# A change to a kernel

A Trainium2 kernel in raw Bass. Each change is traced through the code before it is run; then its result is given, and at the end why.

## The inputs

From the reference program:

~~~python
D_MODEL = 1024
BATCH = 1
SEQ = 256
DEPTH = 1
N_META = 16
ATTN_HEADS = 4
ATTN_HEAD_DIM = 64
ATTN_VALUE_DIM = 2 * ATTN_HEAD_DIM
ATTN_WIDTH = ATTN_HEADS * ATTN_VALUE_DIM
CONV_WIDTH = D_MODEL - ATTN_WIDTH
CONV_K = 3
MIX_WIDTH = ATTN_WIDTH + CONV_WIDTH
IN_PROJ_WIDTH = 3 * ATTN_WIDTH + 3 * CONV_WIDTH
N_EXPERTS = 16
EC_CAPACITY_FACTOR = 2
D_FF_EXPERT = 2 * D_MODEL
ROPE_THETA = 10000.0
Q_BLOCK = 128
NORM_EPS = 1e-6
N_BRANCHES = 4
BRANCH_WIDTH = 512
D_FF = 4 * D_MODEL
DN_HEADS = 4
DN_HEAD_DIM = 128
DN_CONV = 4
DN_CHUNK = 64
MLA_HEADS = 4
MLA_Q_RANK = 256
MLA_KV_RANK = 128
MLA_NOPE = 128
MLA_ROPE = 64
MLA_V = 128
MLA_QK_DIM = MLA_NOPE + MLA_ROPE
SG_GROUPS = 4
SG_GROUP_DIM = 128
SG_CHUNK = 128
FOX_HEADS = 4
FOX_HEAD_DIM = 128
D_IN = sum(IN_SPLITS)
_drawn_inputs = setup_inputs
def setup_inputs(seed=0):
    out = dict(first_inputs(seed))
    for name, value in second_inputs(seed + 1).items():
        if name != "x":
            out[name + "_2"] = value
    return out
def setup_inputs(seed=0):
    import zlib
    import numpy as np
    out = dict(_drawn_inputs(seed))
    spreads = {}
    factors = {'lambda_q1': 8.0,
     'attn_subln_g': 3.729,
     'ffn_norm_g': 3.964,
     'mla_q_norm_g_2': 6.351,
     'mla_kv_norm_g_2': 3.432,
     'mla_qk_q_g_2': 6.075,
     'mla_qk_k_g_2': 6.016,
     'fox_q_norm_g_2': 4.181,
     'fox_k_norm_g_2': 4.613,
     'dn_out_norm_g_2': 3.466,
     'sg_v_norm_g_2': 4.938,
     'sg_b_s_2': 3.411}
    for name, (base, spread) in spreads.items():
        noise = np.random.default_rng([zlib.crc32(name.encode()), seed]).standard_normal(out[name].shape)
        drawn = base * np.exp(spread * noise) if base else spread * noise
        out[name] = __import__('jax').numpy.asarray(drawn.astype(out[name].dtype))
    for name, factor in factors.items():
        out[name] = (out[name] * factor).astype(out[name].dtype)
    return out
~~~

## The kernel

This version passes the check below. Parts that the changes do not touch are left out, as marked.

~~~python
from contextlib import ExitStack
from itertools import cycle
import numpy as np
import concourse.bass as bass
from concourse import mybir
F32 = mybir.dt.float32
F32R = mybir.dt.float32r
I32 = mybir.dt.int32
ALU = mybir.AluOpType
ACT = mybir.ActivationFunctionType
AX = mybir.AxisListType.X
P = 128
D = 1024
L = 272
NM = 16
# ... lines 16 to 23 left out
K_TRIC, K_TRI, K_ONE, K_BLK, K_SEL, K_LEV, K_MB, K_INV = 0, 128, 256, 384, 512, 768, 1536, 1792
# ... lines 25 to 45 left out
P_QKV, P_NAT, P_GATE, P_BRANCH, P_OUT, P_FF1, P_FF2, P_END = 0, 12, 40, 72, 88, 96, 128, 160
# ... lines 47 to 89 left out
    def mark(self, name, *event, by=1):
        self.count[name] = self.count.get(name, 0) + by
        if not self.final:
            assert event not in self.value, event
        self.value[event] = (name, self.count[name])
        return self.sem(name), by
    def at(self, *event):
        if not self.final:
            return None, 0
        name, n = self.value[event]
        return self.sem(name), n
    def now(self, name):
        return self.sem(name), self.count.get(name, 0)
# ... lines 103 to 105 left out
    def wait_ge(self, sem, value):
        if sem is not None and self.reached.get(sem.name, 0) < value:
            self.e.wait_ge(sem, value)
            self.reached[sem.name] = value
class Rehearsal:
    def then_inc(self, sem, by):
        return self
    def take(self, *args, **kw):
        return self
    matmul = transpose = activation = copy = mul = tensor_tensor = tensor_scalar = take
    scalar_tensor_tensor = tensor_reduce = tensor_copy = reciprocal = memset = max = match_replace = take
    tensor_tensor_scan = dma_start = take
    def wait_ge(self, sem, value):
        return self
# ... lines 120 to 125 left out
        before, self.held[bank] = self.held.get(bank), tile
        self.where[tile] = bank
        return before
    def of(self, *tile):
        return self.where.get(tile, 0)
def bc(ap, axis, n):
    a = ap.unsqueeze(axis)
    shape = list(a.shape)
    shape[axis] = n
    return a.broadcast_to(shape)
class Memory:
    def __init__(self, nc):
# ... lines 138 to 175 left out
        self.g8, self.lf, self.beta = small2(4), small2(4), small2(4)
        self.ea = small(4)
        self.GC, self.eg, self.ed, self.egl, self.bg = small(40), small(8), small(8), small(16), small(8)
        self.n8 = [small(8), small(8)]
# ... lines 180 to 186 left out
        at = [ring0]
# ... lines 188 to 195 left out
        at[0] = ring0 + 2048 * (WH_SLOT + 2)
# ... lines 197 to 208 left out
        at[0] = mix0
        self.qraw, self.t1, self.t2 = take("qraw", 2 * L, 2), take("t1", 2 * L, 2), take("t2", 2 * L, 2)
        at[0] = ar0
# ... lines 212 to 223 left out
        at[0] = ar0
        self.XG = take("XG", 8 * 576, 8)
        self.S = sb("S", at[0], 2 * NE * CAP, F32R).rearrange("p (a b c) -> p a b c", a=2, b=NE)
        at[0] += 2 * NE * CAP
        self.GA, self.GT = take("GA", 256, 2), take("GT", 256, 2)
        at[0] = ar0 + 6272
# ... lines 230 to 235 left out
        hi = sb("XNhi", xn0, 2048, F32R).rearrange("p (t c) -> p t c", t=2)
        lo = [sb("XNlo0", xn0 + 2048, 1024, F32R), sb("XNlo1", hx + 2048, 1024, F32R)]
        self.XNp = [[hi[:, ti, :] for ti in range(2)], lo]
        at[0] = ring0
# ... lines 240 to 250 left out
        at[0] = raw0 + 1024 * RAW
        KW = take("KW", NK2 + NW2)
        self.KW, self.KT, self.VW = KW, KW[:, 0:NK2], KW[:, NK2:NK2 + NW2]
        at[0] = ring0 + 2048 * WP_SLOT
# ... lines 255 to 257 left out
        self.BTf = take("BT", 4096)
# ... lines 259 to 270 left out
        R1, R4, BTf = self.R1, self.R4, self.BTf
        def heads(v):
            return v.rearrange("p (h c) -> p h c", h=4)
        def eights(v):
            return v.rearrange("p (r c) -> p r c", r=8)
        self.XB = NN[:, 0:2048].rearrange("p (t c) -> p t c", t=2)
        hu = sb("hu", big0 + 4096, 4096, F32R).rearrange("p (q k c) -> p q k c", q=2, k=8)
        self.hTu = [hu[:, q] for q in range(2)]
        self.tmp = BTf[:, 0:2048].rearrange("p (k c) -> p k c", k=8)
        self.QT = R1[:, 0:3072].rearrange("p (m c) -> p m c", m=12)
        self.cb = R4[:, 0:EARLY * 259].rearrange("p (a c) -> p a c", a=EARLY)
        self.cc = R4[:, 1600:1600 + EARLY * 256].rearrange("p (a c) -> p a c", a=EARLY)
        self.SU = SUV[:, 0:1024].rearrange("p (t c) -> p t c", t=2)
        self.SV = SUV[:, 1024:2048].rearrange("p (t c) -> p t c", t=2)
        self.F = Ff.rearrange("p (q t c) -> p q t c", q=3, t=2)
        self.N = NN.rearrange("p (t m c) -> p t m c", t=2, m=12)
        self.KD = KDT[:, 0:1024].rearrange("p (t h d) -> p t h d", t=2, h=4)
# ... lines 288 to 293 stand in the diff
        self.KB = R4[:, 1024:2048].rearrange("p (t h d) -> p t h d", t=2, h=4)
        self.T4 = R1.rearrange("p (w h c) -> p w h c", w=4, h=4)
        self.LT, self.QK = eights(BTf[:, 0:1024]), eights(BTf[:, 1024:2048])
        self.X, self.XT, self.T1, M0 = (eights(R4[:, 1024 * q:1024 * q + 1024]) for q in range(4))
        self.M = [M0, eights(BTf[:, 2048:3072])]
        self.U, self.WT = self.M
        self.MQ = NN[:, 1024:2560].rearrange("p (t h d) -> p t h d", t=2, h=4)
        self.MK = self.KB
        self.MR = NN[:, 2560:3072].rearrange("p (t h d) -> p t h d", t=2, h=4)
        self.MV = self.KG
        self.Q1, self.Q2 = heads(Ff[:, 0:1024]), heads(Ff[:, 1024:2048])
        self.K1, self.K2 = heads(SUV[:, 0:1024]), heads(SUV[:, 1024:2048])
        self.rope_w = [RT[:, 128 * i:128 * i + 128].rearrange("p (h d) -> p h d", h=4) for i in range(4)]
        self.STs = [heads(R4[:, 1024:1536]), heads(R4[:, 0:512])]
# ... lines 308 to 316 left out
        at[0] = big0
# ... lines 318 to 324 left out
        at[0] = big0 + 16384 + 4 * 256
# ... lines 326 to 335 left out
        w, hi, lo = (v.rearrange("p (k c) -> p k c", k=8) for v in (self.ring[i], self.wh[j % 5], self.ring_lo[i]))
        return w[:, :, c], hi, lo[:, :, c]
    def BT(self, i):
        return self.BTf[:, 1024 * BPOS[i]:1024 * BPOS[i] + 1024].rearrange("p (h c) -> p h c", h=4)
    def gate_room(self, i, m):
        at = (0, 2048, 2048, 0)[i] + m * 256
# ... lines 342 to 356 left out
def pe_program(pe, m, sig, banks):
    e, at, mark = pe.e, sig.at, sig.mark
    PS, ident = m.PS, m.ident
    def room(bank, *tile):
        before = banks.put(bank, *tile)
# ... lines 362 to 370 left out
    for ti, (c0, n) in enumerate(TT):
# ... lines 372 to 384 left out
        hi = m.first_piece(j)[1]
# ... lines 386 to 388 left out
        hi, lo = first(j)
        for k in range(8):
            e.matmul(PS[:, b, 0:L], lo[:, k, :], m.hnp[0][:, k, :], start=False, stop=False)
        for ti in range(3):
# ... lines 393 to 414 left out
        hi, lo = first(8 + p)
        for ti, (c0, n) in enumerate(TT[:2]):
# ... lines 417 to 427 left out
    for ti in range(3):
# ... lines 429 to 437 left out
        ti, h = divmod(u, 4)
# ... lines 439 to 464 left out
        ti, h = divmod(u, 4)
# ... lines 466 to 566 left out
    for ti, (c0, n) in enumerate(TT):
# ... lines 568 to 573 left out
    for ti, (c0, n) in enumerate(TT[:2]):
# ... lines 575 to 609 left out
        for ti in range(2):
# ... lines 611 to 663 left out
    def tile_hT(n, *tile):
        v = [x.rearrange("p (k c) -> p k c", k=8) for x in piece(n)]
        b = room(next(rot), *tile)
        for j in range(4):
            pe.wait_ge(*at("h1 hi", j))
            pe.wait_ge(*at("h1 lo", j))
# ... lines 670 to 680 left out
        hi, lo = (x.rearrange("p (k c) -> p k c", k=8) for x in piece(n))
# ... lines 682 to 691 left out
    for j in range(4):
        b = room(j, "h1", j)
# ... lines 694 to 698 left out
        ins.then_inc(*mark("pe_norm", "in", "h1", j))
# ... lines 700 to 708 left out
    def nat(s):
        g, s4 = divmod(s, 4)
        b0 = 4 if g == 1 else 6
        w = piece(P_NAT + s)
        for k2 in range(2):
            k = 2 * s4 + k2
            for ti in range(2):
                b = room(b0 + ti, "nat", g, ti) if k == 0 else b0 + ti
                for q, (p1, p2) in enumerate(PASSES):
                    ins = e.matmul(PS[:, b, :], m.hT[p1][:, k, ti * 128:ti * 128 + 128], w[p2][:, k2 * 512:k2 * 512 + 512],
                                   start=(k == 0 and q == 0), stop=(k == 7 and q == 2))
                if k == 7 and ti == 0:
                    ins.then_inc(*mark("pe_c_proj", "in", "nat", g, 0))
        ins.then_inc(*mark("pe_c_proj", "nat", s))
# ... lines 723 to 731 left out
    for ti in range(2):
        for q in range(3):
            if (ti, q) == (1, 1):
                nat(8)
            turn4([m.QT[:, 4 * q + h, ti * 128:ti * 128 + 128] for h in range(4)], [("silu", 11)], "N", ti, q).then_inc(*mark("pe_gdn", "in", "N", ti, q))
    g8f = m.g8.rearrange("p t c -> p (t c)")
    tri = m.KT[:, K_TRI:K_TRI + 128]
    tric = m.KT[:, K_TRIC:K_TRIC + 128]
    one = m.KT[:, K_ONE:K_ONE + 128]
    b = room(next(rot), "gc")
    pe.wait_ge(*at("g8"))
    pe.wait_ge(*at("lf"))
    e.matmul(PS[:, b, 0:8], tric, g8f, start=True, stop=True)
    e.matmul(PS[:, b, 8:16], m.KT[:, K_BLK:K_BLK + 128], g8f, start=True, stop=True)
    e.matmul(PS[:, b, 16:24], m.KT[:, K_SEL:K_SEL + 128], g8f, start=True, stop=True)
    e.matmul(PS[:, b, 24:32], m.KT[:, K_SEL + 128:K_SEL + 256], g8f, start=True, stop=True)
    e.matmul(PS[:, b, 32:36], tri, m.lf[:, 0, :], start=True, stop=True)
    e.matmul(PS[:, b, 36:40], one, m.lf[:, 0, :], start=True, stop=False)
    e.matmul(PS[:, b, 36:40], tri, m.lf[:, 1, :], start=False, stop=True).then_inc(*mark("pe_gdn", "in", "gc"))
    for q in range(2):
# ... lines 752 to 763 stand in the diff
            b = room(next(rot), name, ti)
            for t_ in range(2):
                for w_ in range(4):
                    pe.wait_ge(*at("out", "T4", t_, w_))
            for h in range(4):
                ins = e.matmul(PS[:, b, h * 128:h * 128 + 128], m.T4[:, 1, h, ti * 128:ti * 128 + 128],
                               m.T4[:, w, h, ti * 128:ti * 128 + 128], start=True, stop=True)
            ins.then_inc(*mark("pe_gdn", "in", name, ti))
    nat(15)
    for q in range(2):
        b = room(next(rot), "X0", q)
        pe.wait_ge(*at("level", 0))
        for r in range(4):
# ... lines 777 to 851 left out
    for q in range(2):
        pe.wait_ge(*at("out", "dXT", 5, q))
        pe.wait_ge(*at("out", "N", q, 2))
    eight(lambda r: m.XT[:, r, :], lambda r: m.N[:, r // 4, 8 + r % 4, :], "U", 0)
    for ti in range(2):
# ... lines 857 to 859 left out
        ti, r0 = c // 2, 64 * (c % 2)
# ... lines 861 to 897 left out
        for ti in range(2):
# ... lines 899 to 908 left out
        for ti in range(2):
# ... lines 910 to 913 left out
    def row_decay(h):
        b = room(next(rot), "rd", h)
        pe.wait_ge(*at("rows", h))
        e.matmul(PS[:, b, 0:256], one, m.R0, start=True, stop=False)
        e.matmul(PS[:, b, 128:256], one, m.RD, start=False, stop=True).then_inc(*mark("pe_attn2", "in", "rd", h))
# ... lines 919 to 928 left out
        fox, h, ti = UNITS[u]
# ... lines 930 to 945 left out
        ti = UNITS[u][2]
# ... lines 947 to 952 left out
        fox, h, ti = UNITS[u]
# ... lines 954 to 977 left out
        elif u in (5, 7):
# ... lines 979 to 1026 left out
def act_program(act, m, sig, banks, t):
    e, at, mark, now = act.e, sig.at, sig.mark, sig.now
    PS, H = m.PS, m.H
# ... lines 1030 to 1036 left out
    for ti, (c0, n) in enumerate(TT):
        act.wait_ge(*at("x", ti))
        act.wait_ge(*now("act_norm"))
        e.activation(m.junk[0:n, :], H[0:n, ti, :], ACT.Square, accum_out=m.ss[0:n, ti:ti + 1]).then_inc(*mark("act_norm", "ss1", ti))
    def first_hi(j):
        w, hi, lo = m.first_piece(j)
# ... lines 1043 to 1047 left out
        e.copy(hi, w).then_inc(*mark("act_first", "first hi", j))
    def rows_hi(ti):
        c0, n = TT[ti]
        for half in range(2):
            k4 = slice(4 * half, 4 * half + 4)
            act.wait_ge(*at("out", "hnT1", ti, half))
            e.copy(m.hnp[0][:, k4, c0:c0 + n], m.hnT[:, k4, c0:c0 + n]).then_inc(*mark("act_norm", "hn hi", ti, half))
# ... lines 1055 to 1060 left out
    for n in range(8):
# ... lines 1062 to 1068 left out
        if n == 4:
            act.wait_ge(*at("in", "V", 2))
            e.copy(m.V[0:NM, 2, :], PS[96:96 + NM, banks.of("V", 2), :]).then_inc(*mark("act_proj", "V quarter"))
        if n == 3:
# ... lines 1073 to 1076 left out
            act.wait_ge(*at("lambda sums"))
# ... lines 1078 to 1080 left out
    def turned_probs(u):
# ... lines 1082 to 1087 left out
        e.copy(m.AT[:, u % 2, 0:2, 0:n], src).then_inc(*mark("act_attn", "AT half", u))
        e.copy(m.AT[0:NM, u % 2, 2, 0:n], PS[0:NM, b, 256:256 + n]).then_inc(*mark("act_attn", "out", "AT", u))
# ... lines 1090 to 1099 left out
    def out_row(ti):
        w = 512 if ti < 2 else 128
        act.wait_ge(*at("in", "o", ti))
        e.copy(m.O[:, ti, 0:w], PS[:, 7, 0:w]).then_inc(*mark("act_attn", "out", "o", ti))
    def conv_x(i):
# ... lines 1105 to 1108 left out
        e.copy(m.cxs, PS[:, b, 0:L]).then_inc(*mark("act_attn", "out", "conv", i))
# ... lines 1110 to 1112 left out
    for ti in range(2):
        act.wait_ge(*at("in", "V", ti))
        e.copy(m.V[:, ti, :], PS[:, banks.of("V", ti), :]).then_inc(*mark("act_proj", "out", "V", ti))
# ... lines 1116 to 1128 left out
    def square(ti):
# ... lines 1130 to 1132 left out
        e.activation(m.junk[0:n, :], H[0:n, ti, :], ACT.Square, accum_out=m.ss[0:n, ti:ti + 1]).then_inc(*mark("act_out", "ss2", ti))
    def normed_hi(ti):
        act.wait_ge(*at("xn2", ti))
        act.wait_ge(*at("in", "o", 2))
        e.copy(m.XNp[0][ti], m.XN[:, ti, :]).then_inc(*mark("act_out", "xn hi", ti))
    def normed_turned(ti):
# ... lines 1139 to 1142 left out
        e.copy(m.hnT[:, 0:4, c0:c0 + n], src).then_inc(*mark("act_out", "out", "hnT2", ti, 0))
# ... lines 1144 to 1151 left out
    for g in range(1, 4):
        e.copy(m.O[0:NM, g - 1, :], PS[32 * g:32 * g + NM, b, :]).then_inc(*mark("act_out", "wo2 quarter", g))
# ... lines 1154 to 1161 left out
    for ti in (0, 2, 1):
# ... lines 1163 to 1172 left out
    def hi(n):
        if n < P_END:
            act.wait_ge(*at("raw", raw_turn(n)))
            if n >= WR:
                act.wait_ge(*at(*piece_done(n - WR)))
            e.copy(m.wp_hi[n % WR], m.raw[raw_turn(n) % RAW]).then_inc(*mark("act_split", "hi", n))
    for c in range(8):
        b = banks.of("xg", c, 0)
        act.wait_ge(*at("in", "xg", c, 0))
        e.copy(m.XG[:, c, 0:272], PS[:, b, 0:272]).then_inc(*mark("act_moe", "out", "xg", c, 0))
    for ex in range(NE):
# ... lines 1184 to 1192 left out
        e.copy(m.HT[:, 0:4, :], PS[:, b, :].rearrange("p (k c) -> p k c", k=4)).then_inc(*mark("act_moe", "out", "ht", ex, 0))
# ... lines 1194 to 1197 left out
        e.copy(m.Y[64 * par:64 * par + 64, 0:512], PS[0:64, 4, :]).then_inc(*mark("act_moe", "y", ex, 0))
        if ex < NE - 1:
            e.copy(m.Y[64 * par:64 * par + 64, 512:1024], PS[64:128, 4, :]).then_inc(*mark("act_moe", "out", "y", ex))
    for n in range(3):
        hi(n)
    for k in range(8):
        act.wait_ge(*at("in", "h1", k // 2))
        e.mul(m.hTu[0][:, k, :], PS[:, banks.of("h1", k // 2), 256 * (k % 2):256 * (k % 2) + 256],
              m.g1[:, k:k + 1]).then_inc(*mark("act_norm2", "early hi", k))
    hi(3)
    def row_sums(src, c, *event):
        act.wait_ge(*now("act_sums"))
        e.activation(m.JKf, src, ACT.Square, accum_out=c).then_inc(*mark("act_sums", "sums", *event))
    for ti in range(2):
# ... lines 1212 to 1215 left out
    for ti in range(2):
        act.wait_ge(*at("hg", ti))
        row_sums(m.XB[:, ti, :], m.fr[:, 2 + ti:3 + ti], "hg", ti)
    def conv_in(i):
# ... lines 1220 to 1223 left out
        e.copy(m.cb[:, i % EARLY, 3:259], PS[:, banks.of("qkv", i), 0:256]).then_inc(*mark("act_conv", "out", "qkv", i))
# ... lines 1225 to 1231 left out
    for i in range(12):
# ... lines 1233 to 1235 left out
        if i == 2:
            for j in range(4):
                act.wait_ge(*at("out", "h1", j))
                e.copy(m.hT[0][:, 2 * j:2 * j + 2, :], m.tmp[:, 2 * j:2 * j + 2, :]).then_inc(*mark("act_norm2", "h1 hi", j))
# ... lines 1240 to 1243 left out
    def nat_out(g):
        for ti in range(2):
            src = PS[:, banks.of("nat", g, ti), :]
            act.wait_ge(*(at("in", "nat", g, 0) if ti == 0 else at("nat", 4 * g + 3)))
            if g == 0:
                ins = e.copy(m.MS[:, ti, :], src)
# ... lines 1250 to 1255 left out
            else:
                ins = e.copy(m.F[:, g - 4, ti, :], src)
            ins.then_inc(*mark("act_nat", "out", "nat", g, ti))
    def nat(s):
        if s % 4 == 3:
            nat_out(s // 4)
        hi(P_NAT + s + 3)
    for s in range(8):
        nat(s)
        if s < EARLY:
            conv_silu(12 - EARLY + s)
    act.wait_ge(*at("sp abs"))
    e.activation(m.spa, m.spa, ACT.Exp, scale=-1.0).then_inc(*mark("act_gdn", "sp exp"))
    act.wait_ge(*at("out", "nat", 0, 1))
    e.activation(m.beta, m.MS[:, :, 452:456], ACT.Exp, scale=-1.0).then_inc(*mark("act_gdn", "beta exp"))
    act.wait_ge(*at("kw2"))
    e.activation(m.ea, m.VW[:, W_ALOG:W_ALOG + 4], ACT.Exp).then_inc(*mark("act_gdn", "ea"))
    act.wait_ge(*at("sp one"))
# ... lines 1274 to 1287 stand in the diff
    e.activation(m.ed, m.ed, ACT.Exp).then_inc(*mark("act_gdn", "ed exp"))
    e.activation(m.egl, m.GC[:, 16:32], ACT.Exp).then_inc(*mark("act_gdn", "egl"))
    def sums(parts, c, *event):
        for g, v in enumerate(parts):
            if g % 4 == 0:
# ... lines 1293 to 1310 stand in the diff
            act.wait_ge(*at("in", "T4", ti, w))
            e.copy(m.T4[:, w, :, ti * 128:ti * 128 + 128], PS[:, banks.of("T4", ti, w), :].rearrange("p (g c) -> p g c", g=4)).then_inc(*mark("act_gdn", "out", "T4", ti, w))
        nat(13 + ti)
    for ti in range(2):
        for name, dst, c in (("kg", m.KG, m.bg), ("kd", m.KD, m.ed)):
            act.wait_ge(*at("kn", ti))
            act.wait_ge(*at("bg"))
            act.wait_ge(*at("ed exp"))
            for h in range(4):
                event = (name, ti) if h == 3 else (name + " part", ti, h)
                e.mul(dst[:, ti, h, :], m.N[:, ti, 4 + h, :], c[:, 4 * ti + h:4 * ti + h + 1]).then_inc(*mark("act_gdn", *event))
    nat(15)
    for ti in range(2):
        act.wait_ge(*at("out", "nat", 0, ti))
        for name, a, z in (("cq", 0, 256), ("ckv", 256, 384), ("kr", 384, 448)):
            sums([m.MS[:, ti, a:z]], m.c1[name, ti], name, ti)
    def sg_turn(ti):
        act.wait_ge(*at("in", "bt", 2, ti))
        e.copy(m.BT(2)[:, :, ti * 128:ti * 128 + 128], PS[:, banks.of("bt", 2, ti), :].rearrange("p (g c) -> p g c", g=4)).then_inc(*mark("act_side", "out", "bt", 2, ti))
# ... lines 1330 to 1377 left out
    def sg_sums(ti):
        act.wait_ge(*at("out", "nat", 3, ti))
        sums([m.SV[:, ti, 128 * g:128 * g + 128] for g in range(4)], m.c4["sg", ti], "sg", ti)
    def fox_sums(ti, q):
        name = ("fq", "fk")[q]
        act.wait_ge(*at("out", "nat", 4 + q, ti))
        sums([m.F[:, q, ti, 128 * h:128 * h + 128] for h in range(4)], m.c4[name, ti], name, ti)
    for n in range(1, 6):
# ... lines 1386 to 1392 left out
        e.copy(m.T1[:, 0:4, :], PS[:, banks.of("T1", n, 0), :].rearrange("p (r c) -> p r c", r=4)).then_inc(*mark("act_gdn", "out", "T1", n, 0))
        fill(2 * n)
    gate(2)
    for q in range(2):
# ... lines 1397 to 1399 left out
        e.copy(m.U[:, 4 * q:4 * q + 4, :], PS[:, banks.of("U", 0, q), :].rearrange("p (r c) -> p r c", r=4)).then_inc(*mark("act_gdn", "out", "U", 0, q))
    for c in range(4):
        rows = slice(64 * (c % 2), 64 * (c % 2) + 64)
        act.wait_ge(*at("in", "go", c))
        e.copy(m.ON[rows, c // 2, :, :], PS[rows, banks.of("go", c), :].rearrange("p (h d) -> p h d", h=4)).then_inc(*mark("act_gdn", "out", "go", c))
        if c > 0:
            gate(2 + c)
        if c % 2 == 1:
            for c_ in (c - 1, c):
                act.wait_ge(*at("out", "go", c_))
            sums([m.ON[:, c // 2, h, :] for h in range(4)], m.c4["on", c // 2], "on", c // 2)
    def latent_q():
        for ti in range(2):
            for nb in range(2):
# ... lines 1414 to 1417 left out
                e.copy(m.MQ[:, ti, 2 * nb:2 * nb + 2, :], src).then_inc(*mark("act_side", "out", "mq", ti, nb))
    def latent_kv():
        for ti in range(2):
            for nb in range(2):
                act.wait_ge(*at("in", "mkv", ti, nb))
                src = PS[:, banks.of("mkv", ti, nb), :].rearrange("p (h d) -> p h d", h=2)
                e.copy(m.MK[:, ti, 2 * nb:2 * nb + 2, :], src[:, :, 0:128]).then_inc(*mark("act_side", "mk", ti, nb))
                e.copy(m.MV[:, ti, 2 * nb:2 * nb + 2, :], src[:, :, 128:256]).then_inc(*mark("act_side", "out", "mkv", ti, nb))
# ... lines 1426 to 1429 left out
    def softmax(u):
# ... lines 1431 to 1434 left out
        e.activation(S_, S_, ACT.Exp, bias=m.sr[:, o:o + 1], scale=1.0, accum_out=m.sr[:, o + 1:o + 2]).then_inc(*mark("act_attn2", "score exp", u))
    def turned_scores(u):
# ... lines 1437 to 1440 left out
        e.copy(m.PTs[u % 4][:, 0:nk], PS[:, banks.of("pt", u), 0:nk]).then_inc(*mark("act_attn2", "out", "pt", u))
    def value(u):
        fox, h, ti = UNITS[u]
        act.wait_ge(*at("in", "ov", u))
        e.copy(m.BT(3 if fox else 1)[:, h, ti * 128:ti * 128 + 128], PS[:, banks.of("ov", u), 0:128]).then_inc(*mark("act_attn2", "out", "ov", u))
    def query_turn(ti):
# ... lines 1447 to 1450 left out
        e.copy(m.Q2[0:64, :, tsl], PS[0:64, banks.of("q2", ti), :].rearrange("p (g c) -> p g c", g=4)).then_inc(*mark("act_side", "out", "q2", ti))
    def key_turn(ti):
# ... lines 1453 to 1456 left out
        e.copy(m.K2[0:64, :, tsl], PS[0:64, banks.of("k2", ti), :].rearrange("p (g c) -> p g c", g=4)).then_inc(*mark("act_side", "out", "k2", ti))
    for u in range(16):
# ... lines 1459 to 1462 left out
        if u < 4:
# ... lines 1464 to 1466 left out
            if u % 2 == 0:
                sums([m.MQ[:, ti, h, :] for h in range(4)], m.c4["q", ti], "q", ti)
            else:
                sums([m.MK[:, ti, h, :] for h in range(4)], m.c4["k", ti], "k", ti)
        if u in (4, 6):
            query_turn(u // 2 - 2)
        elif u in (5, 7):
# ... lines 1474 to 1479 left out
    for ti in range(2):
        act.wait_ge(*at("out", "bt", 0, ti))
    act.wait_ge(*at("in", "sc2", 15))
    e.copy(m.B0[:, 0, :], m.BTf[:, 1024 * BPOS[0]:1024 * BPOS[0] + 1024]).then_inc(*mark("act_merge", "branch hi", 0))
    for n in range(25, 32):
        gate(n)
    def branch_hi(i):
# ... lines 1487 to 1494 left out
        e.copy(m.BH[:, 0, i % 2, :], m.BTf[:, 1024 * BPOS[i]:1024 * BPOS[i] + 1024]).then_inc(*mark("act_merge", "branch hi", i))
# ... lines 1496 to 1513 left out
    def hidden_hi(i):
        act.wait_ge(*at("squared", i))
        e.copy(m.fh[0][:, i, :], m.RL[:, i % 8, 1, :]).then_inc(*mark("act_ff", "ff hi", i))
    for i in range(32):
# ... lines 1518 to 1521 left out
        e.copy(m.RL[:, i % 8, 0, :], PS[:, banks.of("ff1", i), 256:512]).then_inc(*mark("act_ff", "ff right", i))
# ... lines 1523 to 1531 left out
        for ti in range(2):
# ... lines 1533 to 1541 left out
def piece_done(n):
    if n < P_NAT:
        return "in", "qkv", n
    if n < P_GATE:
        return "nat", n - P_NAT
# ... lines 1547 to 1557 left out
def dve_program(dve, m, sig, banks, t):
    e, at, mark, now = dve.e, sig.at, sig.mark, sig.now
    PS, H = m.PS, m.H
# ... lines 1561 to 1563 left out
    for ti, (c0, n) in enumerate(TT):
# ... lines 1565 to 1570 left out
    for ti, (c0, n) in enumerate(TT):
        for half in range(2):
            dve.wait_ge(*at("in", "hnT1", ti, half))
            src = PS[:, banks.of("hnT1", ti, half), :].rearrange("p (k c) -> p k c", k=4)[:, :, 0:n]
            g = bc(m.vec[:, V_MIXG + half * 4:V_MIXG + half * 4 + 4], 2, n)
            e.tensor_tensor(m.hnT[:, half * 4:half * 4 + 4, c0:c0 + n], src, g, ALU.mult).then_inc(*mark("dve_norm", "out", "hnT1", ti, half))
    def first_lo(j):
        w, hi, lo = m.first_piece(j)
# ... lines 1579 to 1581 left out
    for ti, (c0, n) in enumerate(TT):
# ... lines 1583 to 1592 left out
    e.tensor_tensor(ang.rearrange("p (t c) -> p t c", t=2), bc(m.posf, 2, 32), bc(m.invf, 1, 2), ALU.mult).then_inc(*mark("dve_norm", "ang"))
# ... lines 1594 to 1611 left out
    e.tensor_tensor(m.wr, m.wr, bc(m.cst[:, C_FG:C_FG + 8], 2, 16), ALU.mult).then_inc(*mark("dve_norm", "router gains"))
# ... lines 1613 to 1617 left out
    e.tensor_reduce(m.l2, lt, AX, ALU.add).then_inc(*mark("dve_norm", "lambda sums"))
# ... lines 1619 to 1626 left out
        which, h = divmod(n, 4)
# ... lines 1628 to 1650 left out
    def softmax(u):
# ... lines 1652 to 1654 left out
        for i in range(2):
            dve.wait_ge(*at("in", "s", u, i))
            e.tensor_reduce(rowm[:, i:i + 1], PS[0:n, banks.of("s", u, i), 0:L], AX, ALU.max, negate=True).then_inc(*mark("dve_attn", "rowmax", u, i))
# ... lines 1658 to 1663 left out
        e.reciprocal(rowr, rows).then_inc(*mark("dve_attn", "row inverse", u))
# ... lines 1665 to 1697 left out
    def out_sums(ti):
        H_ = 4 if ti < 2 else 1
        ss, sr = m.oss[:, 4 * ti:4 * ti + H_], m.osr[:, 4 * ti:4 * ti + H_]
        dve.wait_ge(*at("o squares", ti))
        e.tensor_reduce(ss, m.Osq[:, 0:128 * H_].rearrange("p (h d) -> p h d", h=H_), AX, ALU.add).then_inc(*mark("dve_attn", "o sums", ti))
        dve.wait_ge(*now("dve_attn"))
        e.tensor_scalar(sr, ss, 1.0 / 128, EPS, ALU.mult, ALU.add).then_inc(*mark("dve_attn", "o means", ti))
    def out_normed(ti):
# ... lines 1706 to 1712 left out
        e.tensor_tensor(o3, o3, bc(sr, 2, 128), ALU.mult).then_inc(*mark("dve_attn", "o normed", ti))
# ... lines 1714 to 1769 left out
    h0, h1 = H[0:NM, 2, 0:512], H[0:NM, 2, 512:1024]
    dve.wait_ge(*at("wo2 quarter", 3))
    e.tensor_tensor(h0, h0, PS[0:NM, b, :], ALU.add).then_inc(*mark("dve_out", "out", "wo2"))
    e.tensor_tensor(h1, h1, m.O[0:NM, 1, :], ALU.add).then_inc(*mark("dve_out", "meta part"))
    dve.wait_ge(*now("dve_out"))
    e.tensor_tensor(h0, h0, m.O[0:NM, 0, :], ALU.add).then_inc(*mark("dve_out", "meta half"))
    e.tensor_tensor(h1, h1, m.O[0:NM, 2, :], ALU.add).then_inc(*mark("dve_out", "meta rows"))
# ... lines 1777 to 1784 left out
    for ti in (0, 2, 1):
# ... lines 1786 to 1788 left out
        e.tensor_reduce(rmax, PS[0:n, banks.of("lg", ti), 0:16], AX, ALU.max, negate=True).then_inc(*mark("dve_out", "logit max raw", ti))
# ... lines 1790 to 1792 left out
    for ti in (0, 2, 1):
# ... lines 1794 to 1796 left out
        e.reciprocal(rinv, rsum).then_inc(*mark("dve_out", "aff inverse", ti))
# ... lines 1798 to 1822 left out
    for half in range(2):
        e0, e1 = 8 * half, 8 * half + 8
        for ti in range(2):
            e.tensor_tensor(m.S[:, ti, e0:e1, :], bc(m.iota[:, 0:CAP], 1, 8), bc(m.ps[:, ti, e0:e1], 2, CAP), ALU.is_equal).then_inc(*mark("dve_route", "slots", half, ti))
# ... lines 1827 to 1829 left out
    def lo(n):
        if n < P_END:
            dve.wait_ge(*at("hi", n))
            e.tensor_tensor(m.wp_lo[n % WR], m.raw[raw_turn(n) % RAW], m.wp_hi[n % WR].bitcast(F32), ALU.subtract).then_inc(*mark("dve_split", "lo", n))
# ... lines 1834 to 1843 left out
    for ex in range(NE):
# ... lines 1845 to 1849 left out
        if ex % 2 == 0:
            if ex >= 2:
                scattered(p - 1)
            for ti in range(2):
                if p > 0:
                    dve.wait_ge(*at("in", "gt", p - 1))
                e.tensor_tensor(m.GA[:, ti, :].rearrange("p (e s) -> p e s", e=2)[:, :, 0:CAP], m.S[:, ti, 2 * p:2 * p + 2, :].bitcast(F32),
                                bc(m.af[:, ti, 2 * p:2 * p + 2], 2, CAP), ALU.mult).then_inc(*mark("dve_moe", "gated", p, ti))
# ... lines 1858 to 1866 left out
    def turned(k):
        j = k // 2
        return PS[:, banks.of("h1", j), 256 * (k % 2):256 * (k % 2) + 256], m.g1[:, k:k + 1]
# ... lines 1870 to 1875 left out
    for ti in range(2):
        e.tensor_tensor(m.XB[:, ti, :], H[:, ti, :], m.gbc, ALU.mult).then_inc(*mark("dve_norm2", "hg", ti))
    for ti in range(2):
        x = m.fr[:, ti:ti + 1]
        dve.wait_ge(*at("sums", "h", ti))
        e.tensor_scalar(x, x, 1.0 / D, EPS, ALU.mult, ALU.add).then_inc(*mark("dve_norm2", "mean h", ti))
    lo(3)
    for ti in range(2):
        x, y, z = m.fr[:, ti:ti + 1], m.fr[:, 2 + ti:3 + ti], m.fr[:, 4 + ti:5 + ti]
        dve.wait_ge(*at("power h", ti))
        dve.wait_ge(*at("sums", "hg", ti))
# ... lines 1887 to 1889 left out
    for ti in range(2):
        x, z = m.fr[:, ti:ti + 1], m.fr[:, 4 + ti:5 + ti]
        dve.wait_ge(*at("power hg", ti))
        e.tensor_scalar(z, z, x, None, ALU.mult).then_inc(*mark("dve_norm2", "h1 scale", ti))
# ... lines 1894 to 1899 left out
    for k in range(8):
        src, g = turned(k)
        event = ("out", "h1", k // 2) if k % 2 else ("h1 half", k)
        e.scalar_tensor_tensor(m.tmp[:, k, :], src, g, m.ZB, ALU.mult, ALU.mult).then_inc(*mark("dve_norm2", *event))
    lo(5)
    for j in range(4):
        s_ = slice(2 * j, 2 * j + 2)
        dve.wait_ge(*at("h1 hi", j))
        e.tensor_tensor(m.hT[1][:, s_, :], m.tmp[:, s_, :], m.hT[0][:, s_, :].bitcast(F32), ALU.subtract).then_inc(*mark("dve_norm2", "h1 lo", j))
    dve.wait_ge(*at("kw2"))
    for i in range(12):
        lo(i + 6)
        j = i % EARLY
        cb = m.cb[:, i % EARLY, :]
        def cw(k):
            return m.VW[:, W_CONV + 4 * i + k:W_CONV + 4 * i + k + 1]
        dve.wait_ge(*at("conv2 tap", i, 0))
        for k in range(1, 4):
# ... lines 1918 to 1925 stand in the diff
        dve.wait_ge(*at("sums", *event))
        e.tensor_scalar(c, c, mean, EPS, ALU.mult, ALU.add).then_inc(*mark("dve_side", "mean", *event))
    spx, spa, beta = m.spx, m.spa, m.beta
    for ti in range(2):
        dve.wait_ge(*at("out", "nat", 0, ti))
    e.tensor_tensor(spx[:, :, 0:4], m.MS[:, :, 448:452], bc(m.VW[:, W_DT:W_DT + 4], 1, 2), ALU.add).then_inc(*mark("dve_gdn", "sp dt"))
    e.tensor_tensor(spx[:, :, 4:8], m.MS[:, :, 456:460], bc(m.VW[:, W_FB:W_FB + 4], 1, 2), ALU.add).then_inc(*mark("dve_gdn", "sp fb"))
    dve.wait_ge(*now("dve_gdn"))
    e.tensor_scalar(spx[:, :, 4:8], spx[:, :, 4:8], -1.0, None, ALU.mult).then_inc(*mark("dve_gdn", "sp x"))
    dve.wait_ge(*now("dve_gdn"))
# ... lines 1936 to 1941 stand in the diff
    dve.wait_ge(*at("ea"))
    e.scalar_tensor_tensor(m.g8, spa[:, :, 0:4], -1.0, bc(m.ea, 1, 2), ALU.mult, ALU.mult).then_inc(*mark("dve_gdn", "g8"))
    e.tensor_scalar(m.lf, spa[:, :, 4:8], -1.0, None, ALU.mult).then_inc(*mark("dve_gdn", "lf"))
    g8f = m.g8.rearrange("p t c -> p (t c)")
    tric = m.KT[:, K_TRIC:K_TRIC + 128]
    tri = m.KT[:, K_TRI:K_TRI + 128]
    dve.wait_ge(*at("silu", 11))
# ... lines 1949 to 1974 stand in the diff
    for ti in range(2):
        c = m.n8[ti]
        s_ = slice(4 * ti, 4 * ti + 4)
        N = m.N
        dve.wait_ge(*at("power", "n8", ti))
        e.tensor_scalar(c[:, 0:4], c[:, 0:4], 128.0 ** -0.5, None, ALU.mult).then_inc(*mark("dve_gdn", "q power", ti))
        dve.wait_ge(*now("dve_gdn"))
        scaled(N[:, ti, 0:4, :], N[:, ti, 0:4, :], c[:, 0:4], 128, "qn", ti)
        scaled(N[:, ti, 4:8, :], N[:, ti, 4:8, :], c[:, 4:8], 128, "kn", ti)
        dve.wait_ge(*now("dve_gdn"))
        dve.wait_ge(*at("eg"))
        scaled(m.KB[:, ti], N[:, ti, 4:8, :], beta[:, ti, :], 128, "kb", ti)
        scaled(m.QD[:, ti], N[:, ti, 0:4, :], m.eg[:, s_], 128, "qd", ti)
        nat(10 + ti)
# ... lines 1989 to 1999 stand in the diff
        for ti in range(2):
            dve.wait_ge(*at("in", name, ti))
            e.tensor_tensor(dst[:, 4 * ti:4 * ti + 4, :], PS[:, banks.of(name, ti), :].rearrange("p (h c) -> p h c", h=4),
                            m.DT[:, 4 * ti:4 * ti + 4, :], ALU.mult).then_inc(*mark("dve_gdn", "out", name, ti))
    nat(15)
    def latent_norm(ti):
        parts = (("cq", 0, 256, 1.0 / 256), ("ckv", 256, 384, 1.0 / 128), ("kr", 384, 448, None))
        for name, a, z, mean in parts[:2]:
            v = m.MS[:, ti, a:z]
            dve.wait_ge(*at("power", name, ti))
            dve.wait_ge(*at("sums", "kr", ti))
            e.tensor_scalar(v, v, m.c1[name, ti], None, ALU.mult).then_inc(*mark("dve_side", name, ti))
    def latent_means(ti):
        mean_of(m.c1["cq", ti], 1.0 / 256, "cq", ti)
        mean_of(m.c1["ckv", ti], 1.0 / 128, "ckv", ti)
# ... lines 2015 to 2020 left out
    def sg_norm(ti):
        c = m.c4["sg", ti]
        mean_of(c, 1.0 / 128, "sg", ti)
# ... lines 2024 to 2036 left out
    def fox_norm(ti, q):
# ... lines 2038 to 2040 left out
        mean_of(c, 1.0 / 128, name, ti)
        dve.wait_ge(*at("power", name, ti))
        e.tensor_tensor(v4, v4, bc(c, 2, 128), ALU.mult).then_inc(*mark("dve_side", "fox normed", ti, q))
# ... lines 2044 to 2047 left out
            dve.wait_ge(*at("kd", ti_))
        e.tensor_scalar(m.FT[q][:, :, ti * 128:ti * 128 + 128], PS[:, banks.of("ft", ti, q), :].rearrange("p (g c) -> p g c", g=4),
                        m.VW[:, W_FQ + q:W_FQ + q + 1], None, ALU.mult).then_inc(*mark("dve_side", "out", "ft", ti, q))
    def gate(n):
        lo(P_GATE + n + 3)
    def fill(n):
        if n == 1:
            nat(16)
        elif n == 2:
            nat(17)
            latent_means(0)
            latent_means(1)
        elif n == 3:
# ... lines 2061 to 2068 stand in the diff
        elif n == 5:
            nat(21)
            latent_turn(1)
            nat(22)
            sg_norm(1)
        elif n == 6:
            nat(23)
            sg_mix(0)
        elif n == 7:
            nat(24)
            sg_mix(1)
            nat(25)
            fox_norm(0, 0)
        elif n == 8:
# ... lines 2083 to 2092 left out
    for q in range(2):
        dve.wait_ge(*at("in", "X0", q))
        e.tensor_tensor(m.X[:, 4 * q:4 * q + 4, :], bc(m.ident, 1, 4), PS[:, banks.of("X0", q), :].rearrange("p (r c) -> p r c", r=4), ALU.subtract).then_inc(*mark("dve_gdn", "out", "X0", q))
    dve.wait_ge(*at("level", 0))
    e.tensor_tensor(m.XT, bc(m.ident, 1, 8), m.M[0], ALU.subtract).then_inc(*mark("dve_gdn", "XT 0"))
    dve.wait_ge(*at("sgw"))
    e.tensor_tensor(m.SW, m.SW, bc(tri, 1, 4), ALU.mult).then_inc(*mark("dve_gdn", "SW"))
# ... lines 2100 to 2122 left out
    for c in range(4):
        ti, r0 = c // 2, 64 * (c % 2)
# ... lines 2125 to 2136 left out
        if c < 3:
# ... lines 2138 to 2140 left out
            e.tensor_tensor(m.SD, m.STs[c % 2], bc(m.egl[:, o:o + 4], 2, 128), ALU.mult).then_inc(*mark("dve_gdn", "faded", c))
# ... lines 2142 to 2157 left out
        for ti in range(2):
# ... lines 2159 to 2162 left out
    def on_norm(ti):
        v, c = m.ON[:, ti], m.c4["on", ti]
        mean_of(c, 1.0 / 128, "on", ti)
# ... lines 2166 to 2169 left out
            e.scalar_tensor_tensor(v[:, h, :], v[:, h, :], c[:, h:h + 1], m.Z[:, ti, 128 * h:128 * h + 128], ALU.mult, ALU.mult).then_inc(*mark("dve_gdn", *event))
# ... lines 2171 to 2183 left out
    def softmax(u):
        fox, h, ti = UNITS[u]
# ... lines 2186 to 2196 left out
        e.tensor_reduce(m.sr[:, o:o + 1], S_, AX, ALU.max, negate=True).then_inc(*mark("dve_attn2", "score max", u))
        dve.wait_ge(*at("score exp", u))
        e.reciprocal(m.sr[:, o + 2:o + 3], m.sr[:, o + 1:o + 2]).then_inc(*mark("dve_attn2", "score inverse", u))
        dve.wait_ge(*now("dve_attn2"))
        e.tensor_scalar(S_, S_, m.sr[:, o + 2:o + 3], None, ALU.mult).then_inc(*mark("dve_attn2", "probs", u))
    def query_power(ti):
        mean_of(m.c4["q", ti], 1.0 / 192, "q", ti)
# ... lines 2204 to 2206 left out
    def key_power(ti):
        c = m.c4["k", ti]
        dve.wait_ge(*at("sums", "k", ti))
        e.tensor_scalar(c, c, m.c1["kr", ti], None, ALU.add).then_inc(*mark("dve_side", "k sums", ti))
        dve.wait_ge(*now("dve_side"))
        e.tensor_scalar(c, c, 1.0 / 192, EPS, ALU.mult, ALU.add).then_inc(*mark("dve_side", "mean", "k", ti))
    def key_norm(ti):
        c = m.c4["k", ti]
        dve.wait_ge(*at("power", "k", ti))
        e.tensor_tensor(m.MK[:, ti], m.MK[:, ti], bc(c, 2, 128), ALU.mult).then_inc(*mark("dve_side", "k scaled", ti))
        dve.wait_ge(*at("k rotated", ti))
        e.tensor_tensor(m.MR[:, ti], bc(m.KR[:, ti, :], 1, 4), bc(c, 2, 64), ALU.mult).then_inc(*mark("dve_side", "kr scaled", ti))
# ... lines 2219 to 2236 left out
        elif u in (9, 12):
# ... lines 2238 to 2241 left out
    def branch_lo(i):
# ... lines 2243 to 2245 left out
        hi, lo_ = (m.BH[:, q, i % 2, :] if i > 0 else m.B0[:, q, :] for q in range(2))
        e.tensor_tensor(lo_, m.BTf[:, 1024 * BPOS[i]:1024 * BPOS[i] + 1024], hi.bitcast(F32),
# ... lines 2248 to 2280 left out
        for ti in range(2):
# ... lines 2282 to 2295 left out
    for i in range(32):
# ... lines 2297 to 2304 left out
        if i in (8, 10):
            r = m.fr[:, 4 + i // 2:5 + i // 2]
            dve.wait_ge(*at("sums", "h2", i // 2 - 4))
            e.tensor_scalar(r, r, 1.0 / D, EPS, ALU.mult, ALU.add).then_inc(*mark("dve_norm2", "mean h2", i // 2 - 4))
            dve.wait_ge(*now("dve_norm2"))
            e.reciprocal(r, r).then_inc(*mark("dve_norm2", "h2 scale", i // 2 - 4))
# ... lines 2311 to 2314 left out
        for ti in range(2):
# ... lines 2316 to 2319 left out
def pool_program(pool, m, sig, banks, t):
    e, at, mark, now = pool.e, sig.at, sig.mark, sig.now
    mhalf, KT, VW = m.mhalf, m.KT, m.VW
    pool.wait_ge(*at("mhalf"))
    for ti, (c0, n) in enumerate(TT):
# ... lines 2325 to 2337 left out
    for ti, (c0, n) in enumerate(TT):
        pool.wait_ge(*at("out", "o", ti))
        if ti > 0:
            pool.wait_ge(*at("o sums", ti - 1))
        pool.wait_ge(*now("pool_first"))
        w, H_ = (512, 4) if ti < 2 else (128, 1)
        e.tensor_tensor(m.Osq[:, 0:w], m.O[:, ti, 0:w], m.O[:, ti, 0:w], ALU.mult).then_inc(*mark("pool_first", "o squares", ti))
# ... lines 2345 to 2348 left out
    for ti in (0, 2, 1):
# ... lines 2350 to 2364 left out
        for ti in range(2):
# ... lines 2366 to 2381 left out
    for name, table, o in (("q", m.rope_q, W_QG + 128), ("k", m.rope_k, W_KG + 128)):
        g1, g2 = (bc(VW[:, o + 32 * i:o + 32 * i + 32], 1, 2) for i in range(2))
        for i, (a, g) in enumerate(((m.cosN, g1), (m.sinN, g2), (m.cosN, g2), (m.sinN, g1))):
            e.tensor_tensor(table[:, i], a, g, ALU.mult).then_inc(*mark("pool_side", "table", name, i))
    for ti in range(2):
        power(m.n8[ti], 8, "n8", ti)
# ... lines 2388 to 2395 left out
    for ti in range(2):
        pool.wait_ge(*at("out", "nat", 0, ti))
        turned(m.KR[:, ti, :], m.MS[:, ti, 384:448], [m.rope_k[:, i, ti, :] for i in range(4)], [m.kr_w[:, i, :] for i in range(4)], "k rotated", ti)
    def level_mask(n):
        pool.wait_ge(*now("pool_side"))
        mask = KT[:, K_LEV + 128 * n:K_LEV + 128 * n + 128]
        e.tensor_tensor(m.M[n % 2], m.LT, bc(mask, 1, 8), ALU.mult).then_inc(*mark("pool_side", "level", n))
    for ti in range(2):
# ... lines 2404 to 2428 left out
    for ti in range(2):
        power(m.c4["on", ti], 4, "on", ti)
    def queries_turned(ti):
        x = m.MQ[:, ti, :, 128:192]
        pool.wait_ge(*at("sums", "q", ti))
        pool.wait_ge(*at("in", "mkv", 1, 1))
        turned(x, x, [bc(m.rope_q[:, i, ti, :], 1, 4) for i in range(4)], m.rope_w, "q rotated", ti)
    for ti in range(2):
# ... lines 2437 to 2446 left out
def sp_program(sp, m, sig, banks, t):
    e, at, mark = sp.e, sig.at, sig.mark
# ... lines 2449 to 2460 left out
    def freed(i):
# ... lines 2462 to 2474 left out
        if s < 17:
            return [("in", "o", 2), ("out", "conv", 11), ("o sums", 2)]
# ... lines 2477 to 2531 left out
        m.PS = ctx.enter_context(nc.psum_tensor("PS", [P, 8, 512], F32))
        sig = Signals(lambda name: ctx.enter_context(nc.semaphore(name)))
        banks = Banks()
# ... lines 2535 to 2557 left out
def pack_T(w):
    K, N = w.shape
    return np.ascontiguousarray(w.reshape(K // 128, 128, N // 256, 256).transpose(2, 1, 0, 3)).reshape(N // 256, 128, -1)
def pack_N(w):
    K, N = w.shape
    a = w.reshape(K // 512, 4, 128, N // 512, 512).transpose(3, 0, 2, 1, 4)
# ... lines 2564 to 2568 left out
def pack_R(w):
    K, N = w.shape
    return np.ascontiguousarray(w.reshape(K // 256, 2, 128, N).transpose(0, 2, 1, 3)).reshape(-1, 128, 2 * N)
# ... lines 2572 to 2649 left out
~~~

## The check

Each version is built for the chip and then run in the instruction-level simulator with its race detector on. The run must end, and the outputs must be finite and agree with the reference within bounds. A version can fail by a data race, a semaphore race, a deadlock, NaN or inf, wrong values, a read of memory that it has not written, or a refusal by the build. The simulator fills memory that was never written with NaN and refuses most reads of bytes that still belong to an earlier tile. The race detector takes semaphore waits and drains, with what follows from them, as order. Queue order serves between TensorE's matmuls and transposes, except in the row-tile case below; on another engine it does not order a compute instruction's write after an earlier compute instruction's read, whatever the distance. It also counts as data races, when nothing orders them, two engines on one PSUM bank and 32-partition quadrant, reads included; two matmuls from different row tiles of one tiling mode into one bank and quadrant; and two Pool instructions in which different Q7 cores both read or both write the same 16 partitions, the cores being counted from each operand's start partition. A wait on an engine's compute instruction covers its earlier compute instructions. Most reads of SBUF or PSUM bytes last written under another tensor's name are refused, padding included.

## Change 1, to the kernel above

~~~diff
--- before.py
+++ after.py
@@ -288,6 +288,7 @@
         self.DT = eights(KDT[:, 1024:2048])
         self.RBf = R4[:, 2200:3224]
         self.RB = eights(self.RBf)
+        self.squares = BTf[:, 0:2048].rearrange("p (t g c) -> p t g c", t=2, g=8)
         self.FT = [heads(v) for v in (NN[:, 0:1024], KDT[:, 1024:2048])]
         self.CT2 = RT[:, 256:512]
         self.QD = R4[:, 0:1024].rearrange("p (t h d) -> p t h d", t=2, h=4)
@@ -752,12 +753,14 @@
         b = room(next(rot), "dec", q)
         pe.wait_ge(*at("RB"))
         e.matmul(PS[:, b, :], one, m.RBf[:, 512 * q:512 * q + 512], start=True, stop=True).then_inc(*mark("pe_gdn", "in", "dec", q))
-    for s in range(9, 13):
+    for s in range(9, 12):
         nat(s)
     for ti in range(2):
         for w, (src, name) in enumerate(((m.N[:, ti, 0:4], "qn"), (m.N[:, ti, 4:8], "kn"), (m.KB[:, ti], "kb"), (m.QD[:, ti], "qd"))):
             turned = [("out", "N", t_, q) for t_ in range(2) for q in range(3)]
             turn4([src[:, h, :] for h in range(4)], [(name, ti), *turned], "T4", ti, w).then_inc(*mark("pe_gdn", "in", "T4", ti, w))
+        if ti == 0:
+            nat(12)
         nat(13 + ti)
     for w, name in ((2, "LT"), (0, "QK")):
         for ti in range(2):
@@ -1274,14 +1277,20 @@
     e.activation(m.spa, m.spa, ACT.Ln).then_inc(*mark("act_gdn", "sp ln"))
     nat(8)
     for ti in range(2):
-        act.wait_ge(*at("in", "N", ti, 0))
-        e.copy(m.N[:, ti, 0:4, :], PS[:, banks.of("N", ti, 0), :].rearrange("p (g c) -> p g c", g=4)).then_inc(*mark("act_gdn", "out", "N", ti, 0))
-    for ti in range(2):
+        if ti == 1:
+            act.wait_ge(*at("in", "N", 1, 0))
+            e.copy(m.N[:, 1, 0:4, :], PS[:, banks.of("N", 1, 0), :].rearrange("p (g c) -> p g c", g=4)).then_inc(*mark("act_gdn", "out", "N", 1, 0))
         act.wait_ge(*at("in", "N", ti, 2))
         act.wait_ge(*at("beta"))
         for h in range(4):
             event = ("out", "N", ti, 2) if h == 3 else ("v part", ti, h)
             e.mul(m.N[:, ti, 8 + h, :], PS[:, banks.of("N", ti, 2), 128 * h:128 * h + 128], m.beta[:, ti, h:h + 1]).then_inc(*mark("act_gdn", *event))
+    for ti in range(2):
+        act.wait_ge(*at("out", "N", ti, 0))
+        act.wait_ge(*at("out", "N", ti, 1))
+        for j in range(4):
+            act.wait_ge(*at("h1 lo", j))
+        e.activation(m.squares[:, ti], m.N[:, ti, 0:8, :], ACT.Square).then_inc(*mark("act_gdn", "qk squares", ti))
     act.wait_ge(*at("out", "gc"))
     e.activation(m.eg, m.GC[:, 0:8], ACT.Exp).then_inc(*mark("act_gdn", "eg"))
     act.wait_ge(*at("ed"))
@@ -1293,18 +1302,16 @@
                 act.wait_ge(*now("act_sums"))
             said = ("sums", *event) if g == len(parts) - 1 else ("sum", g, *event)
             e.activation(m.JK[:, g % 4, 0:v.shape[1]], v, ACT.Square, accum_out=c[:, g:g + 1]).then_inc(*mark("act_sums", *said))
-    for ti in range(2):
-        act.wait_ge(*at("out", "N", ti, 0))
-        act.wait_ge(*at("out", "N", ti, 1))
-        sums([m.N[:, ti, g, :] for g in range(8)], m.n8[ti], "n8", ti)
+    hi(P_NAT + 12)
     for q in range(2):
         act.wait_ge(*at("out", "dec", q))
         e.activation(m.DT[:, 4 * q:4 * q + 4, :], m.DT[:, 4 * q:4 * q + 4, :], ACT.Exp).then_inc(*mark("act_gdn", "decay exp", q))
-    hi(P_NAT + 12)
+    hi(P_NAT + 13)
     act.wait_ge(*now("act_sums"))
+    act.wait_ge(*at("eg"))
     e.activation(m.JK[:, 0, 0:1], m.eg[:, 0:1], ACT.Gelu_apprx_tanh).then_inc(*mark("act_sums", "table"))
     nat_out(2)
-    for s in range(10, 13):
+    for s in range(11, 13):
         hi(P_NAT + s + 3)
     for ti in range(2):
         for w in (0, 2):
@@ -1918,8 +1925,14 @@
             dve.wait_ge(*now("dve_conv"))
             event = ("conv2", i) if k == 3 else ("conv2 tap", i, k)
             e.scalar_tensor_tensor(m.cc[:, j, :], cb[:, k:k + 256], cw(k), m.cc[:, j, :], ALU.mult, ALU.add).then_inc(*mark("dve_conv", *event))
-    for n in range(18, P_NAT + 8 + 3):
+    def qk_turned(ti, q):
+        dve.wait_ge(*at("in", "N", ti, q))
+        e.tensor_copy(m.N[:, ti, 4 * q:4 * q + 4, :], PS[:, banks.of("N", ti, q), :].rearrange("p (g c) -> p g c", g=4)).then_inc(*mark("dve_gdn", "out", "N", ti, q))
+    for n in range(18, P_NAT + 8 + 2):
         lo(n)
+    qk_turned(0, 0)
+    qk_turned(0, 1)
+    lo(P_NAT + 8 + 2)
     def nat(s):
         lo(P_NAT + s + 3)
     def mean_of(c, mean, *event):
@@ -1936,6 +1949,10 @@
     e.scalar_tensor_tensor(spa, spx, -1.0, spx, ALU.mult, ALU.max).then_inc(*mark("dve_gdn", "sp abs"))
     dve.wait_ge(*at("sp exp"))
     e.tensor_scalar(spa, spa, 1.0, None, ALU.add).then_inc(*mark("dve_gdn", "sp one"))
+    dve.wait_ge(*at("beta exp"))
+    e.tensor_scalar(beta, beta, 1.0, None, ALU.add).then_inc(*mark("dve_gdn", "beta one"))
+    dve.wait_ge(*now("dve_gdn"))
+    e.reciprocal(beta, beta).then_inc(*mark("dve_gdn", "beta"))
     dve.wait_ge(*at("sp ln"))
     e.scalar_tensor_tensor(spa, spx, 0.0, spa, ALU.max, ALU.add).then_inc(*mark("dve_gdn", "sp"))
     dve.wait_ge(*now("dve_gdn"))
@@ -1949,26 +1966,25 @@
     dve.wait_ge(*now("dve_gdn"))
     e.tensor_tensor(m.RB, bc(tric, 1, 8), bc(g8f, 2, 128), ALU.mult).then_inc(*mark("dve_gdn", "RB"))
     nat(8)
-    dve.wait_ge(*at("beta exp"))
-    e.tensor_scalar(beta, beta, 1.0, None, ALU.add).then_inc(*mark("dve_gdn", "beta one"))
-    dve.wait_ge(*now("dve_gdn"))
-    e.reciprocal(beta, beta).then_inc(*mark("dve_gdn", "beta"))
-    for ti in range(2):
-        dve.wait_ge(*at("in", "N", ti, 1))
-        e.tensor_copy(m.N[:, ti, 4:8, :], PS[:, banks.of("N", ti, 1), :].rearrange("p (g c) -> p g c", g=4)).then_inc(*mark("dve_gdn", "out", "N", ti, 1))
+    qk_turned(1, 1)
     dve.wait_ge(*at("in", "gc"))
     e.tensor_copy(m.GC, PS[:, banks.of("gc"), 0:40]).then_inc(*mark("dve_gdn", "out", "gc"))
     dve.wait_ge(*now("dve_gdn"))
     e.tensor_tensor(m.ed, m.GC[:, 8:16], m.GC[:, 0:8], ALU.subtract).then_inc(*mark("dve_gdn", "ed"))
-    dve.wait_ge(*at("eg"))
-    e.tensor_tensor(m.bg, beta.rearrange("p t c -> p (t c)"), m.eg, ALU.mult).then_inc(*mark("dve_gdn", "bg"))
     for q in range(2):
         dve.wait_ge(*at("in", "dec", q))
+        dve.wait_ge(*now("dve_gdn"))
         for r in range(4):
             event = ("out", "dec", q) if r == 3 else ("decay", q, r)
             e.tensor_scalar(m.DT[:, 4 * q + r, :], PS[:, banks.of("dec", q), r * 128:r * 128 + 128],
                             m.GC[:, 4 * q + r:4 * q + r + 1], 0.0, ALU.subtract, ALU.min).then_inc(*mark("dve_gdn", *event))
-        mean_of(m.n8[q], 1.0, "n8", q)
+        if q == 0:
+            for ti in range(2):
+                dve.wait_ge(*at("qk squares", ti))
+                e.tensor_reduce(m.n8[ti], m.squares[:, ti], AX, ALU.add).then_inc(*mark("dve_gdn", "sums", "n8", ti))
+                mean_of(m.n8[ti], 1.0, "n8", ti)
+    dve.wait_ge(*at("eg"))
+    e.tensor_tensor(m.bg, beta.rearrange("p t c -> p (t c)"), m.eg, ALU.mult).then_inc(*mark("dve_gdn", "bg"))
     nat(9)
     def scaled(dst, src, c, W, *event):
         e.tensor_tensor(dst, src, bc(c, 2, W), ALU.mult).then_inc(*mark("dve_gdn", *event))
@@ -1989,11 +2005,12 @@
     nat(12)
     for q in range(2):
         dve.wait_ge(*at("decay exp", q))
-    e.tensor_tensor(m.DT, m.DT, bc(tric, 1, 8), ALU.mult).then_inc(*mark("dve_gdn", "DT"))
     for ti in range(2):
         for w in (1, 3):
             dve.wait_ge(*at("in", "T4", ti, w))
             e.tensor_copy(m.T4[:, w, :, ti * 128:ti * 128 + 128], PS[:, banks.of("T4", ti, w), :].rearrange("p (g c) -> p g c", g=4)).then_inc(*mark("dve_gdn", "out", "T4", ti, w))
+        if ti == 0:
+            e.tensor_tensor(m.DT, m.DT, bc(tric, 1, 8), ALU.mult).then_inc(*mark("dve_gdn", "DT"))
         nat(13 + ti)
     dve.wait_ge(*now("dve_gdn"))
     for name, dst in (("LT", m.LT), ("QK", m.QK)):
@@ -2061,8 +2078,8 @@
             nat(18)
             latent_norm(0)
             nat(19)
+        elif n == 4:
             latent_norm(1)
-        elif n == 4:
             nat(20)
             latent_turn(0)
             sg_norm(0)
~~~

### Trace

1. Hunks in order.
- Memory: `squares = BTf[:, 0:2048]`, viewed (2, 8, 128), a new alias.
- PE: `nat(12)` moves behind the ti=0 T4 turns.
- ACT head: the N(0,0) copy is gone, N(1,0) sits between the v parts, and two `Square` activations into `m.squares` are added.
- ACT sums: the n8 `sums` are gone, `hi(24)` and `hi(25)` move, a wait on "eg" is added, and the `hi` range shrinks.
- DVE: `qk_turned` is defined; (0,0) and (0,1) go before `lo(22)`.
- DVE: the beta pair moves up to the sp chain.
- DVE: `qk_turned(1, 1)` replaces two copies, the n8 reduction goes into the decay loop, and bg moves below it.
- DVE: the DT mask goes behind the T4(0, 1 and 3) copies.
- DVE: `latent_norm(1)` moves from fill 3 to fill 4.

2. Shape and legality of the view. 2·8·128 = 2048 columns, so `m.squares[:, ti]` is [P, 8, 128], matching `m.N[:, ti, 0:8, :]`. The reduction along X gives [P, 8], and `n8` is `small(8)`. ACT and DVE both work in SBUF here, and `qk_turned` has one PSUM source and an SBUF destination, which VectorE may do.

3. Who else owns those bytes? `m.tmp` is BTf[:, 0:2048], and `LT` and `QK` are its two halves. All are slices of the one tensor "BT". DVE writes tmp; ACT "h1 hi" and DVE "h1 lo" read it. Could the ACT square overwrite tmp while a read is open? ACT waits for `at("h1 lo", j)`, j=0..3, which covers the DVE reads. Each DVE "h1 lo" waited for `at("h1 hi", j)`, so ACT's own tmp reads are ordered through DVE, not merely by ACT's queue. Closed.

4. The later side: DVE writes LT and QK over squares. DVE waited for both "qk squares", which orders ACT's writes. Its own reduction reads are ordered by `dve.wait_ge(*now("dve_gdn"))` in front of the LT loop, because the reduction marks dve_gdn. That holds.

5. N bytes written earlier by DVE. N(0,0) and N(0,1) are NN[:, 0:1024], formerly XB[:, 0]. ACT read XB in `row_sums`, and DVE waited for `at("sums", "hg", ti)`, which also orders DVE's earlier hg write. Any PE read of XB lies earlier in the PE stream than "in N 0 0", on which `qk_turned(0, 0)` waits. Same tensor name, NN. No open access.

6. Can DVE block at `qk_turned(0, 0)` before `lo(22)`? P_NAT is 12, so lo runs 18..21 first. PE needs pieces 12..19 for nat 0..7, and 20 for nat(8), which stands only before N(1,1). The turns need "silu 11", whose conv2 steps are done in DVE's preceding loop. ACT's nat(0..7) issues hi(15..22); nat_out(1) needs PE nat(7), which is piece 19, already split. hi(22) never waits for lo(22), since lo(22) waits for it. "sp abs" comes later on DVE, but ACT needs it only after that loop. No cycle.

7. The PSUM rotation. The size of `rot` is left out; let it be R. PE order is N00 N01 N02 N10 N11 N12 gc dec0 dec1, then T4. ACT frees N02, N10, N12; DVE frees N00, N01, N11, gc, dec. With R=4, N11 needs N00 out, N12 needs N01, gc needs N02, dec0 needs N10 and dec1 needs N11. N02's release waits for "beta", now computed before `qk_turned(1, 1)`. With R=2, N11 needs N02 and N12 needs N10, both ACT releases in that order. Each release precedes what waits for it, and a bank is reused only after its "out" event, so no two engines meet on a bank.

8. The beta chain. ACT issues sp exp, beta exp and ea, then waits "sp one". DVE marks "sp one", then waits "beta exp". ACT's beta exp needs nothing from DVE after "sp abs". DVE separates beta one and the reciprocal by a `now` wait. Then "sp ln" is free to come. Closed.

9. The n8 loop. ACT's squares wait for out N(1,1), marked by DVE in front of the gc copy, and for ACT's own N(1,0) through `at("out", "N", 1, 0)`. DVE at q=0 writes four decay blocks, then waits for the squares. ACT reaches them without gc or dec, so no cycle. The reduction marks ("sums", "n8", ti), and `mean_of` waits for exactly that, covering the read-after-write that the Trainium skill's Vector page says the drain does not make safe. The old `sums` marks for n8 are removed, so no event is marked twice. The later in-place qn and kn writes of N follow the "qk squares" waits, so ACT's reads are finished, and ACT's N(1,0) write with them.

10. The moved "eg" wait. Do the decay blocks lose order on GC? `dve.wait_ge(*now("dve_gdn"))` inside the loop orders the GC copy. bg waits for "eg" and reads beta, whose reciprocal is covered by that same wait. ACT's Gelu table access reads `m.eg`; its new `at("eg")` supplies the order formerly carried otherwise, and JK is covered by `now("act_sums")`.

11. The piece sequence on ACT: nat(8) gives 23, then 24, 25, then s=11,12 give 26, 27, then nat(13) gives 28. None is skipped or repeated. DVE gives lo 23, 24, 25, 26, 27, 28 as before. WR is left out; with WR = 4, hi(27) waits for piece 23, nat 11, which precedes the T4 turns, and hi(30) waits for piece 26, nat 14, which PE issues right behind the T4(1, ·) turns.

12. PE nat(12) opens ("nat", 3) on banks 6 and 7 and waits for out nat 2. ACT's nat_out(2) waits for nat 11, still in front of the T4 loop. T4(0, 0..3) need no nat 12. Piece 24 is split by DVE nat(9), earlier than kn. T4(1, ·) follows nat 13, piece 25, split by nat(10). The stream advances.

13. The DT mask: both "decay exp" waits stand in front of it, and `now("dve_gdn")` stands between it and the LT product. Closed.

14. `latent_norm(1)` is now in fill 4, still ahead of `latent_turn(1)` in fill 5. PE's matching side turns are left out. A cycle would need PE to wait for the ti=1 norm ahead of the chain product DVE awaits between fills 3 and 4; no printed line shows that.

15. Correction to step 11: the raw ring also limits hi(24) and hi(25). RAW's value is left out, but hi(25) can need at most lo(24), which DVE's nat(9) issues once "eg" and hi(24) are there, both earlier on ACT. No cycle.

16. Weighing. The riskiest new access is the squares write over tmp, closed by `act.wait_ge(*at("h1 lo", j))`, with the LT overwrite closed by the `now("dve_gdn")` wait. The remaining doubt is the side order of step 14. The forecast is a pass.

Verdict before the run: it passes the check (chance of passing: 85 in 100).

### Result

The version passed the check. It also gave the right result on a Trainium2 chip.

## Why change 1 passed

A near version failed with a data race:

~~~text
RaceCondition: Single-core race (core 0)
READ(sb_sm_53) without proper synchronization with prior op WRITE(sb_sm_53) which is Activation instruction #296, but this READ is only synchronized with Activation instructions through #295.
Prior Instruction I-1548 : ACT Activation wait:S[dve_gdn]>=15 out=[dt.float32@sb_sm_53_set+528:[[768, 128], [1, 8]]] in=[dt.float32@sb_sm_53_set+488:[[768, 128], [1, 8]], 0, 1, 0] func=ActivationFunctionType.Exp  update:S[act_gdn]++1
[cut]
~~~

From that version to this one:

~~~diff
--- before.py
+++ after.py
@@ -1309,4 +1309,5 @@
     hi(P_NAT + 13)
     act.wait_ge(*now("act_sums"))
+    act.wait_ge(*at("eg"))
     e.activation(m.JK[:, 0, 0:1], m.eg[:, 0:1], ACT.Gelu_apprx_tanh).then_inc(*mark("act_sums", "table"))
     nat_out(2)
~~~

The easiest place to break is the Gelu call on ACT that reads `m.eg[:, 0:1]`. An earlier ACT instruction, the Exp into `m.eg`, writes those bytes and marks "eg" on `act_gdn`. `act.wait_ge(*now("act_sums"))` reaches only as far as the last `act_sums` event, which after the change is older than that Exp, so it does not order this read.

In the kernel before the change the order came in more than one way. The n8 `sums` stood behind the Exp on ACT and marked `act_sums`, so `now("act_sums")` covered the Exp as an earlier instruction; the change removes those sums. A second way was through DVE. DVE waited for "eg", computed `bg`, and only then marked ("out", "dec", q), for which ACT waits before its decay exps. The change moves `bg` and its "eg" wait below the decay loop. DVE's last ACT event before ("out", "dec", 1) is now ("qk squares", 1), the instruction just before the "eg" Exp.

The near version's message matches this. The prior write is an Exp of 8 columns on `act_gdn`, instruction #296, and the read is synchronized only through #295. The reading instruction is not printed, but the only added line stands directly before the Gelu, and the printed DVE reads of `m.eg` follow DVE's own wait for "eg", so the read is the Gelu's. `act.wait_ge(*at("eg"))` restores the order.

The deciding rule is the stated check: waits and drains make order, and ACT's queue does not. The Vector page also treats a same-engine read-after-write as needing a semaphore. Six ACT instructions stand between the write and the read; whether the near version misreads on a chip is not run.

The trace in hindsight. The forecast was right. Step 10 decided it: "its new `at("eg")` supplies the order formerly carried otherwise". It did not name the former carriers, among them the n8 `sums` behind `now("act_sums")` and DVE's "eg" wait ahead of ("out", "dec", q). Step 16 ranked the squares write over tmp as riskiest, whereas the near version failed at the "eg" read. 

Step 5 on PE reads of XB, step 7 on the size of `rot`, step 14 on PE's side turns and step 15 on RAW rested on left-out lines. The pass settles steps 14 and 15 for this build: no deadlock arose.

To carry over. When a wait on one engine is moved below the events another engine waits for, or the last marks before a `now` wait are removed, look for same-engine reads that were ordered only through them, and give each a wait of its own.
